# A change to a kernel

A Trainium2 kernel in raw Bass. Each change is traced through the code before it is run; then its result is given, and at the end why.

## The inputs

From the reference program:

~~~python
D_MODEL = 1024
BATCH = 1
SEQ = 512
DEPTH = 1
DEC_BATCH = 8
DEC_SEQ = 4
PAST_LEN = 512
PAGE_SIZE = 128
MIX_WIDTH = D_MODEL
HG_HEADS = 4
HG_DIM = (MIX_WIDTH // 2) // HG_HEADS
HG_WIDTH = HG_HEADS * HG_DIM
HG_CHUNK = 32
MB_HEADS = 8
MB_DIM = (MIX_WIDTH - HG_WIDTH) // MB_HEADS
MB_WIDTH = MB_HEADS * MB_DIM
MB_BLOCK = 256
MB_TOPK = 3
MB_QBLK = 64
IN_WIDTHS = (HG_WIDTH, HG_WIDTH, HG_WIDTH, HG_WIDTH, MB_WIDTH, MB_WIDTH, MB_WIDTH)
IN_PROJ = sum(IN_WIDTHS)
MEM_LEN = 256
XA_HEADS = 4
XA_DIM = D_MODEL // XA_HEADS
N_GROUPS = 4
EXP_PER_GROUP = 8
N_EXPERTS = N_GROUPS * EXP_PER_GROUP
EXP_TOPK = 2
D_EXPERT = D_MODEL
MOE_BLK = 128
RMS_EPS = 1e-6
kernel_name = 'hymba_hgrn2_moba_hmoe_step'
~~~

The reference program's inputs, by name, type and shape:

~~~text
x_prompt: float32 [1, 512, 1024]
x_sample: float32 [8, 4, 1024]
state_hgrn: float32 [1, 8, 4, 128, 128]
cache_moba_k: float32 [1, 40, 128, 8, 64]
cache_moba_v: float32 [1, 40, 128, 8, 64]
cache_mem_k: float32 [1, 8, 256, 4, 256]
cache_mem_v: float32 [1, 8, 256, 4, 256]
page_table: int32 [8, 4]
mem_prompt: float32 [1, 256, 1024]
g_mix: float32 [1, 1024]
w_in: float32 [1, 1024, 3584]
hg_lb: float32 [2, 512]
hg_norm: float32 [1, 128]
w_out: float32 [1, 1024, 1024]
g_cross: float32 [1, 1024]
g_mem: float32 [1, 1024]
w_xq: float32 [1, 1024, 1024]
w_xk: float32 [1, 1024, 1024]
w_xv: float32 [1, 1024, 1024]
w_xo: float32 [1, 1024, 1024]
g_ffn: float32 [1, 1024]
w_grp: float32 [1, 1024, 4]
b_grp: float32 [1, 4]
w_exp: float32 [1, 1024, 32]
b_exp: float32 [1, 32]
w1: float32 [1, 32, 1024, 1024]
w3: float32 [1, 32, 1024, 1024]
w2: float32 [1, 32, 1024, 1024]
g_final: float32 [1024]
~~~

## The kernel

This version passes the check below. Parts that the changes do not touch are left out, as marked.

~~~python
from contextlib import ExitStack
import numpy as np
import concourse.bass as bass
from concourse import mybir
F32 = mybir.dt.float32
U32 = mybir.dt.uint32
I32 = mybir.dt.int32
ACT = mybir.ActivationFunctionType
ALU = mybir.AluOpType
AX = mybir.AxisListType.X
P = 128
D = 1024
KC = D // P
SEQ = 512
NT = SEQ // P
NB, NQ = 8, 4
NS = NB * NQ
TOK = SEQ + NS
TILES = [(i, P) for i in range(NT)] + [(NT, NS)]
HG, HD = 4, 128
CH, SUB = 32, 8
NCH = SEQ // CH
MB, MD = 8, 64
PAGE, NPG, NPHYS = 128, 4, 40
# ... lines 25 to 28 left out
NE = NG * EPG
# ... lines 30 to 35 left out
def constants():
# ... lines 37 to 43 left out
    for j in range(1, CH // SUB):
        for ch in range(NCH):
            s0 = (ch % (P // CH)) * CH
# ... lines 47 to 49 left out
    ms = (r[:, None] // NQ == r[None] // NQ) & (r[:, None] <= r[None])
# ... lines 51 to 81 left out
WBLOCKS = [("w_in", IN[n], n) for n in ("mk", "hf", "hq", "mq", "mv", "hg", "hi")] + \
          [("w_xk", 0, "xk0"), ("w_xk", 1, "xk1"), ("w_xv", 0, "xv0"), ("w_xv", 1, "xv1"),
           ("w_out", 0, "o0"), ("w_out", 1, "o1"), ("w_xq", 0, "xq0"), ("w_xq", 1, "xq1"),
# ... lines 85 to 90 stand in the diff
    jobs = []
    def add(eng, *name):
        jobs.append((name, eng))
    def turned(what, tiles):
        for i, _ in tiles:
            add("A", what, i, 0)
            add("V", what, i, 1)
    def all_of(eng, what, numbers=range(5)):
        for n in numbers:
            add(eng, what, n)
# ... lines 101 to 128 left out
    for p in range(MB // 2 + 1):
# ... lines 130 to 134 left out
        if p < MB // 2:
# ... lines 136 to 140 left out
            if p == 2:
                for c in range(4):
                    add("AV"[c % 2], "memKT", c)
# ... lines 144 to 192 stand in the diff
                add("A", "XS", h, i)
# ... lines 194 to 214 left out
    for n, i in enumerate(LAST_HALF):
        if n:
            add("V", "rank", n - 1)
        turned("h3T", [(i, 0)])
        add("V", "logit", i)
# ... lines 220 to 225 stand in the diff
        self.psum = psum
        self.jobs = plan_jobs()
        self.number, self.rank, seen = {}, {}, {"A": 0, "V": 0}
# ... lines 229 to 235 left out
        self.emptied = {"A": sem("act_emptied"), "V": sem("dve_emptied")}
    def bank(self, *name):
        return self.psum[BANKS[self.number[name] % RING]]
    def wait_filled(self, eng, *name):
        eng.wait_ge(self.filled, self.number[name] + 1)
    def wait_emptied(self, eng, *name):
        who = self.jobs[self.number[name]][1]
        eng.wait_ge(self.emptied[who], self.rank[name] + 1)
    def wait_free(self, pe, *name):
        n = self.number[name] - RING
        if n >= 0:
            self.wait_emptied(pe, *self.jobs[n][0])
    def fills(self, ins, *name):
        ins.then_inc(self.filled, 1)
    def empties(self, ins, *name):
        ins.then_inc(self.emptied[self.jobs[self.number[name]][1]], 1)
class Steps:
    def __init__(self, sem):
        self.sem, self.n = sem, 0
# ... lines 255 to 260 left out
def step_kernel(nc, a):
    with ExitStack() as ctx:
        def sb(name, shape, dt=F32):
            return ctx.enter_context(nc.sbuf_tensor(name, shape, dt))
        def sem(name):
            return ctx.enter_context(nc.semaphore(name))
        ring = sb("ring", [P, 12, 2, D])
        r_x = sb("r_x", [P, 5 * D])
        r_h = sb("r_h", [P, KC * TOK])
        r_mix = sb("r_mix", [P, KC * TOK])
        r_c = sb("r_c", [P, 16 * TOK])
# ... lines 272 to 277 left out
        gcol = sb("gcol", [P, 2, KC])
        mvs = sb("mvs", [NS, 512])
        srows = sb("srows", [P, P])
        before = sb("before", [P, P])
        ones = sb("ones", [P, P])
# ... lines 283 to 305 left out
        psum_t = ctx.enter_context(nc.psum_tensor("psum", [P, 8, 512], F32))
        psum = [psum_t[:, n, :] for n in range(8)]
        tok_rows = nc.dram_tensor("tok_rows", [TOK, D], F32, kind="Internal").ap()
        out_rows = nc.dram_tensor("out_rows", [NBLK * CAP, D], F32, kind="Internal").ap()
        def part(buf, at, *shape):
            n = int(np.prod(shape))
            v = buf[:, at:at + n]
            if len(shape) == 1:
                return v
            names = "abcd"[:len(shape)]
            kw = {c: s for c, s in zip(names[1:], shape[1:])}
            return v.rearrange(f"p ({' '.join(names)}) -> p {' '.join(names)}", **kw)
# ... lines 318 to 324 left out
        xr = part(r_x, 0, 5, D)
        hT = part(r_h, 0, KC, TOK)
        mixT = part(r_mix, 0, KC, TOK)
        hn = [part(r_c, D * n, D) for n in range(2)]
        qh = part(r_c, 0, HG, TOK)
# ... lines 330 to 334 left out
        mv = part(flat, TAIL + 4096, NT, 512)
# ... lines 336 to 351 left out
        state = part(r_x, 2048, 6, HG, HD)
        kdn = part(r_h, 0, NT, HG, HD)
# ... lines 354 to 360 stand in the diff
              for n in range(2)]
        kbuf = [part(r_h, 0, NPG, 512), part(r_c, 8 * TOK, NPG, 512), part(flat, TAIL + 4096, NPG, 512)]
# ... lines 363 to 370 left out
        memx = part(flat, KV + 6144, MT, D)
        memT = part(r_h, 4 * TOK, KC, MEM)
# ... lines 373 to 378 stand in the diff
        xpt = [part(r_h, 2048 + 1024 * n, MT, SEQ) for n in range(2)]
        xkbuf = [part(flat, TAIL + 2048 * n, MT, D) for n in range(3)]
# ... lines 381 to 411 left out
        ms, cs = (rt[name].rearrange("p (n e) -> p n e", n=5) for name in ("ms", "cs"))
# ... lines 413 to 415 left out
        xT = part(r_c, 2048, KC, P)
# ... lines 417 to 423 left out
        J = Banks(nc, psum, sem)
# ... lines 425 to 428 left out
        w_in = [sem(f"wslot{n}_in") for n in range(2)]
        w_first_in = sem("first_half_of_mk_in")
        mem_in = sem("mem_in")
        s0_in = sem("s0_in")
        k_in = [sem(f"k{n}_in") for n in range(3)]
# ... lines 434 to 440 stand in the diff
        exped = sem("exped")
# ... lines 442 to 445 left out
        qkx_done = sem("qx_and_vhx_done")
# ... lines 447 to 453 left out
        scaled, wr_done = sem("row_scales"), sem("router_weights_scaled")
# ... lines 455 to 461 stand in the diff
        wm_in = [sem(f"moe_w{r}_in") for r in range(6)]
        wm_odd_in = [sem(f"moe_odd_w{r}_in") for r in range(2)]
        up_used, down_used = sem("moe_up_weights_used"), sem("moe_down_weights_used")
        xg_in = sem("xg_in")
        xt_full, xt_free = sem("xt_full"), sem("xt_free")
# ... lines 467 to 481 left out
        x_rows = a["x_prompt"].rearrange("b (i p) d -> p (b i) d", p=P)
        x_samp = a["x_sample"].rearrange("b t d -> (b t) d")
        y_rows = a["y_prompt"].rearrange("b (i p) d -> p (b i) d", p=P)
        y_samp = a["y_sample"].rearrange("b t d -> (b t) d")
        def rows(i):
            return P if i < NT else NS
        def tok(i):
            return slice(P * i, P * i + rows(i))
# ... lines 490 to 496 stand in the diff
            last[f"xo{n}"] = ("x2", n, (NT, LAST_HALF[-1])[n])
# ... lines 498 to 514 left out
        def _(sp):
# ... lines 516 to 520 left out
            def weights(tag):
                n = WPOS[tag]
                name, col, _ = WBLOCKS[n]
                if n >= 2:
                    J.wait_filled(sp, *last[WBLOCKS[n - 2][2]])
                src = a[name][0].rearrange("(k p) n -> p k n", p=P)[:, :, 512 * col:512 * (col + 1)]
                if tag == "mk":
                    sp.dma_start(wslot[n % 2][:, 0:KC // 2, :], src[:, 0:KC // 2, :]).then_inc(w_first_in, 16)
# ... lines 529 to 536 stand in the diff
                    sp.dma_start(xvbuf[b % 4], a["cache_mem_v"][0][b].rearrange("(m p) h d -> p m (h d)", p=P))\
                        .then_inc(xv_in, 16)
            def key_pages(b):
                load_pages(sp, pages, kbuf[b % 3], "cache_moba_k", b, k_in[b % 3])
# ... lines 541 to 550 left out
            key_pages(1)
# ... lines 552 to 567 stand in the diff
                weights(tag)
# ... lines 569 to 577 left out
            for half in range(2):
                J.wait_filled(sp, *last[f"xo{half}"])
# ... lines 580 to 585 stand in the diff
                    sp.wait_ge(up_used, 4 * b + (4 * n + r - 7))
# ... lines 587 to 624 left out
        def _(pool):
# ... lines 626 to 643 left out
            for k in range(NE // XBLK):
                pool.dma_start(out_rows[XBLK * CAP * k:XBLK * CAP * (k + 1), :].rearrange("(p r) (c d) -> p (r c) d", p=P, d=P),
                               zeros[:, :].unsqueeze(1).to_broadcast([P, n, P])).then_inc(zeros_out, 16)
            pool.dma_start(gain[:, :], a["g_mem"].to_broadcast([P, D])).then_inc(gain_in, 16)
            pool.dma_start(memx, a["mem_prompt"].rearrange("b (i p) d -> p (b i) d", p=P)).then_inc(mem_in, 16)
# ... lines 649 to 663 stand in the diff
            pool.dma_start(rt["bias"][:, 0:NG], a["b_grp"].to_broadcast([P, NG])).then_inc(rtw_in, 16)
            pool.dma_start(rt["bias"][:, 8:40], a["b_exp"].to_broadcast([P, NE])).then_inc(rtw_in, 16)
# ... lines 666 to 715 left out
        def _(act):
# ... lines 717 to 723 left out
            def norm_root(n, src, junk=None):
                r = src.shape[0]
                rstd_root(n, src, D, hn[n % 2][0:r, :] if junk is None else junk)
# ... lines 727 to 730 left out
            def sample_rows(*what):
                evac(srows[:, :], *what, "rows", view=lambda s: s[:, 0:P])
            def turned(what, i):
                evac(hT[:, 0:4, tok(i)], what, i, 0,
                     view=lambda s: s.rearrange("p (k t) -> p k t", k=4)[:, :, 0:rows(i)])
# ... lines 736 to 856 left out
            def turn_heads(i):
                evac(mixT[:, 0:HG, tok(i)], "hgT", i,
                     view=lambda s: s[:, 0:HG * rows(i)].rearrange("p (h t) -> p h t", h=HG))
            def probs(p, n):
                act.wait_ge(s_share, 2 * NT * p + n + 1)
                x = pb[n % 2][n // 2]
                act.activation(x, x, ACT.Copy, scale=stat[:, 3, n:n + 1]).then_inc(s_prob, 1)
            def mem_evac(n, i):
                dst = memv[:, i, 512 * (n % 2):512 * (n % 2 + 1)] if n >= 2 else memk[n][:, i, :]
                evac(dst, "mem", n, i)
            def keys_out(n):
# ... lines 868 to 874 stand in the diff
                        J.wait_filled(act, "OT", (g - 2) // 2)
# ... lines 876 to 903 left out
            act.dma_start(a["hg_prompt"][0, 0].rearrange("h k v -> k h v"), state[:, NCH % 6, :, :]).then_inc(out_s, 16)
            pair_out(MB // 2 - 1)
            J.wait_emptied(act, "o", NT - 1)
            act.activation(hy0[:, 0:NT, :], hss[:, 0:NT, :], ACT.Abs_reciprocal_sqrt, scale=1.0 / HD, bias=EPS).then_inc(o_root, 1)
# ... lines 908 to 921 stand in the diff
                act.activation(sx, sx, ACT.Exp, bias=stat[:, 1, 0:1], accum_out=stat[:, 2, 0:1]).then_inc(ss_exp, 1)
            def sample_probs(g):
                if g:
                    J.wait_filled(act, "Os", g - 1)
                evac(ptS, "Pt", g, view=lambda s: s.rearrange("p (j n) -> p j n", j=NPG))
            def sample_out(g):
                if g:
# ... lines 929 to 958 stand in the diff
                if c < 4:
                    ins = act.activation(qT[:, 4 * half + c, 0:SEQ], s, ACT.Copy, scale=XD ** -0.5)
                else:
# ... lines 962 to 972 stand in the diff
# ... lines 973 to 1013 left out
            for n, i in enumerate(LAST_HALF):
# ... lines 1015 to 1026 left out
                act.dma_start(tok_rows[P * i:P * i + rows(i), :], row).then_inc(rows_out[n % 2], 16)
            act.wait_ge(r_exp_in, 1)
            act.activation(rt["ge"], rt["ge"], ACT.Exp).then_inc(r_exp, 1)
# ... lines 1030 to 1037 stand in the diff
                act.wait_ge(up_used, 8 * j + 4 * (c + 1))
                if reused(j, c):
                    act.wait_ge(up_free, 2 * j + (c - 1))
                act.activation(he[u], psum[2 + 2 * u], ACT.Exp, scale=-1.0).then_inc(up_exp, 1)
# ... lines 1042 to 1079 left out
            with act.If(n_ov > 0):
                with act.Fori(NE // 2, NBLK // 2) as j:
                    with act.If(2 * j - NE < n_ov):
# ... lines 1083 to 1088 left out
                        act.activation(nt[0:1, 3, bass.ds(j - NE // 2, 1)], ss[0:1, 0:1], ACT.Copy).then_inc(late_stored, 1)
            act.activation(nt[0:1, 3, 21:22], ss[0:1, 0:1], ACT.Copy).then_inc(moe_done, 1)
            act.activation(nt[0:1, 3, 20:21], ss[0:1, 0:1], ACT.Abs_reciprocal_sqrt)
            for i, r in TILES:
                act.wait_ge(xr_new, i + 1)
                rstd_root(17 + i, xr[0:r, i, :], D, yg[i][0][0:r, :])
# ... lines 1095 to 1102 stand in the diff
            def v(ins):
                st.did(ins)
                st.settle(dve)
# ... lines 1106 to 1114 left out
            def norm_scale(n, src, out):
                r = src.shape[0]
                dve.wait_ge(rooted, n + 1)
                y = refined(y0[0:r, n:n + 1], ss[0:r, n:n + 1], D, [nt[0:r, k, n:n + 1] for k in range(3)], 1)
                dve.scalar_tensor_tensor(out=out, in0=src, scalar=y, in1=gain[0:r, :], op0=ALU.mult, op1=ALU.mult)\
                    .then_inc(normed, 1)
            def turned(what, i):
                evac(hT[:, 4:8, tok(i)], what, i, 1,
                     view=lambda s: s.rearrange("p (k t) -> p k t", k=4)[:, :, 0:rows(i)])
# ... lines 1124 to 1283 left out
            def sample_heads_normed():
                dve.wait_ge(o_root, 2)
                y = refined(hy0[:, NT, 0:1], hss[:, NT, 0:1], HD, [hnt[:, k, NT, 0:1] for k in range(3)], 1)
                dve.tensor_scalar(ghs, ghs, y, None, ALU.mult).then_inc(heads_done, 1)
# ... lines 1288 to 1296 left out
            def pair_scores(p):
                for n in range(2 * NT):
# ... lines 1299 to 1308 left out
                    softmax_stats(x, n, s_max)
# ... lines 1310 to 1333 stand in the diff
                ins = dve.tensor_tensor(vhx[n], vhs.unsqueeze(1).to_broadcast([P, 4, HD]),
                                        bsel[:, 4 * n:4 * n + 4].unsqueeze(2).to_broadcast([P, 4, HD]), ALU.mult)
            ins.then_inc(qkx_done, 1)
            heads_normed()
            gate_applied(NT)
            def sample_states(n):
                half, h = n // HG, n % HG
                J.wait_filled(dve, "Us", n)
                for b in range(4 * half, 4 * half + 4):
                    ins = dve.scalar_tensor_tensor(out=s0[:, b, h, :], in0=s0[:, b, h, :],
                                                   scalar=dl[:, h, NCH + b:NCH + b + 1],
                                                   in1=J.bank("Us", n)[:, HD * (b % 4):HD * (b % 4 + 1)],
                                                   op0=ALU.mult, op1=ALU.add)
                J.empties(ins, "Us", n)
            def keys_turned(b):
                if b >= 2:
                    dve.wait_ge(sc_full, b // 2)
                for c in (1, 3):
                    evac(kT[b % 2][:, c, :], "KT", b, c)
            def sample_probs(g):
# ... lines 1354 to 1364 left out
            def new_probs_turned(g):
                if g:
                    J.wait_filled(dve, "Os", g - 1)
                evac(ptn[0:NS, :], "Ptn", g, view=lambda s: s[0:NS, 0:P])
            def out_turned(g):
                J.wait_filled(dve, "OsT", g)
                s = J.bank("OsT", g).rearrange("p (c b m) -> p c b m", c=4, b=4)
                for h in range(MB):
                    rr = slice(64 * (h % 2), 64 * (h % 2) + 64)
# ... lines 1374 to 1401 stand in the diff
                if i < NT:
# ... lines 1403 to 1408 left out
            def first_half(what, meanwhile):
                for i, _ in TILES:
# ... lines 1411 to 1436 stand in the diff
                        J.wait_filled(dve, "XS", h, i2)
# ... lines 1438 to 1440 left out
                if h:
# ... lines 1442 to 1449 stand in the diff
                        J.wait_emptied(dve, "XS", h, i2)
# ... lines 1451 to 1551 left out
            def rows_placed(n):
                i = LAST_HALF[n]
                r = rows(i)
                J.wait_filled(dve, "rank", n)
# ... lines 1556 to 1566 stand in the diff
            v(dve.memset(part(early, 0, 576), 0.0))
            v(dve.memset(cs[:, 0, :], 0.0))
# ... lines 1569 to 1571 left out
            dve.tensor_tensor(wr, wr, gcol[:, 0, :].unsqueeze(2).to_broadcast([P, KC, 40]), ALU.mult).then_inc(wr_done, 1)
# ... lines 1573 to 1581 left out
                    gate_inputs(n)
# ... lines 1583 to 1590 stand in the diff
            i = LAST_HALF[NT]
# ... lines 1592 to 1595 left out
            v(dve.tensor_tensor(big, R["cnt"].unsqueeze(2).to_broadcast([P, NE, 8]),
                                steps[:, :].unsqueeze(1).to_broadcast([P, NE, 8]), ALU.is_gt))
# ... lines 1598 to 1634 left out
            def overflow_routed():
# ... lines 1636 to 1642 left out
                dve.tensor_scalar(table[:, NE // 2:NBLK // 2], psum[7][:, 0:XBLK // 2], float(NONE), None, ALU.add)\
# ... lines 1644 to 1651 stand in the diff
                step = 6 * j + 3 * c
# ... lines 1653 to 1656 left out
                dve.tensor_tensor(he[u], he[u], psum[2 + 2 * u], ALU.mult).then_inc(dve_moe, 1)
# ... lines 1658 to 1695 left out
        def _(pe):
            def turn(what, i, n, ready, rows_src=None):
# ... lines 1698 to 1707 left out
            def weights(tag):
                n = WPOS[tag]
                pe.wait_ge(w_in[n % 2], 16 * (n // 2 + 1))
                return wslot[n % 2]
            def quarters(s, i, w, lhs):
                for k in range(KC):
                    for n in range(4):
# ... lines 1715 to 1724 stand in the diff
                    s = J.bank(what, *key, c)
# ... lines 1726 to 1732 left out
            def rows_of(name, i, w, lhs, inside={}):
# ... lines 1734 to 1810 left out
            def turn_heads(i):
                pe.wait_ge(heads_done, i + 1)
                J.wait_free(pe, "hgT", i)
                if i == NT:
                    J.fills(pe.transpose(J.bank("hgT", i)[:, 0:P], ghs, ident[:, :]), "hgT", i)
                    return
                for h in range(HG):
                    ins = pe.transpose(J.bank("hgT", i)[:, P * h:P * (h + 1)], gh[:, i, HD * h:HD * (h + 1)], ident[:, :])
                J.fills(ins, "hgT", i)
# ... lines 1820 to 1909 left out
            pe.wait_ge(qkx_done, 1)
            s = J.bank("o", NT)
            pe.matmul(s[:, 0:HD], atts[:, :], vhs, start=True, stop=False, skip_group_check=True)
            for b in range(NB):
                for h in range(HG):
# ... lines 1915 to 1923 stand in the diff
                    J.fills(pe.matmul(J.bank("Us", n), kds[rr, :], vhx[half][rr, :, :], start=True, stop=True,
                                      tile_position=(NS * h, 0)), "Us", n)
            def keys_turned(b):
                pe.wait_ge(k_in[b % 3], 16 * NPG * (b // 3 + 1))
                for c in range(4):
                    J.wait_free(pe, "KT", b, c)
                    for j in range(NPG):
                        ins = pe.transpose(J.bank("KT", b, c)[:, P * j:P * (j + 1)], kbuf[b % 3][:, j, P * c:P * (c + 1)],
                                           ident[:, :])
                    J.fills(ins, "KT", b, c)
# ... lines 1934 to 1951 left out
            def probs_turned(g):
# ... lines 1953 to 1972 left out
            def out_turned(g):
                J.wait_free(pe, "OsT", g)
                J.wait_emptied(pe, "Os", g)
# ... lines 1976 to 2008 stand in the diff
                    if i == NT:
                        J.wait_emptied(pe, *samples)
# ... lines 2011 to 2029 stand in the diff
            J.wait_emptied(pe, "memKT", 3)
# ... lines 2031 to 2080 left out
            def mem_out(g):
                J.wait_emptied(pe, "XPt", g)
                pe.wait_ge(xv_in, 16 * 4 * (g + 1))
                for half in range(2):
                    J.wait_free(pe, "XOs", g, half)
                    for j in range(MT):
                        for b in range(4):
                            ins = pe.matmul(J.bank("XOs", g, half)[32 * b:32 * b + 32, :], xptS[:, j, 32 * b:32 * b + 32],
                                            xvbuf[b][:, j, 512 * half:512 * (half + 1)], start=(j == 0), stop=(j == MT - 1),
                                            skip_group_check=True)
# ... lines 2091 to 2138 left out
            def ranks(n):
                r = rows(LAST_HALF[n])
                J.wait_free(pe, "rank", n)
                pe.wait_ge(picked, n + 1)
                s = J.bank("rank", n)
# ... lines 2144 to 2153 stand in the diff
                for k in range(2):
# ... lines 2155 to 2172 left out
            ranked_and_turned(NT)
# ... lines 2174 to 2182 stand in the diff
            def rows_turned(j):
# ... lines 2184 to 2285 left out
~~~

## The check

Each version is built for the chip and then run in the instruction-level simulator with its race detector on. The run must end, and the outputs must be finite and agree with the reference within bounds. A version can fail by a data race, a semaphore race, a deadlock, NaN or inf, wrong values, a read of memory that it has not written, or a refusal by the build. The simulator fills memory that was never written with NaN and refuses most reads of bytes that still belong to an earlier tile. The race detector takes semaphore waits and drains, with what follows from them, as order. Queue order serves between TensorE's matmuls and transposes, except in the row-tile case below; on another engine it does not order a compute instruction's write after an earlier compute instruction's read, whatever the distance. It also counts as data races, when nothing orders them, two engines on one PSUM bank and 32-partition quadrant, reads included; two matmuls from different row tiles of one tiling mode into one bank and quadrant; and two Pool instructions in which different Q7 cores both read or both write the same 16 partitions, the cores being counted from each operand's start partition. A wait on an engine's compute instruction covers its earlier compute instructions. Most reads of SBUF or PSUM bytes last written under another tensor's name are refused, padding included.

## Change 1, to the kernel above

~~~diff
--- before.py
+++ after.py
@@ -85,6 +85,7 @@
            ("w_xo", 0, "xo0"), ("w_xo", 1, "xo1")]
 WPOS = {n: i for i, (_, _, n) in enumerate(WBLOCKS)}
 LAST_HALF = [NT] + list(range(NT))
+X1_HALF = [0, 1, 2, 3, NT]
 BANKS = (0, 1, 2, 3, 4, 5, 7)
 RING = len(BANKS)
 def plan_jobs():
@@ -144,49 +145,61 @@
             mem_job(p, 1)
             add("A", "o", p)
     add("A", "o", NT)
-    def keys_turned(what, b):
+    def keys_turned(what, b, engines="AVAV"):
         for c in range(4):
-            add("AV"[c % 2], what, b, c)
-    keys_turned("KT", 0)
+            add(engines[c], what, b, c)
+    all_of("V", "Us", range(4))
+    keys_turned("KT", 0, "AAAA")
+    all_of("V", "Us", range(4, 8))
+    keys_turned("KT", 1)
     all_of("A", "hgT", range(NT))
-    keys_turned("KT", 1)
+    add("V", "x1", 0, 0)
+    keys_turned("KT", 2)
+    add("V", "x1", 0, 1)
     add("A", "hgT", NT)
-    all_of("V", "Us", (0, 1))
-    keys_turned("KT", 2)
-    all_of("V", "Us", (2, 3))
     keys_turned("KT", 3)
     add("V", "Sn", 0)
-    all_of("V", "Us", (4, 5))
+    add("V", "x1", 0, 2)
     keys_turned("KT", 4)
-    all_of("V", "Us", (6, 7))
-    keys_turned("KT", 5)
     add("A", "Pt", 0)
     add("V", "Ptn", 0)
+    keys_turned("KT", 5)
     add("A", "Os", 0)
+    add("V", "x1", 0, 3)
     keys_turned("KT", 6)
     add("V", "OsT", 0)
     keys_turned("KT", 7)
     add("V", "Sn", 1)
+    add("V", "x1", 1, 0)
     add("A", "Pt", 1)
     add("V", "Ptn", 1)
+    add("V", "x1", 1, 1)
     add("A", "Os", 1)
+    turned("h2T", [(0, 0)])
+    add("V", "OsT", 1)
+    add("V", "x1", 1, 2)
+    turned("h2T", [(1, 0)])
+    add("V", "x1", 0, NT)
+    add("V", "x1", 1, 3)
+    turned("h2T", [(2, 0)])
+    add("V", "x1", 1, NT)
+    turned("h2T", [(3, 0)])
     def first_half(what, samples):
         for i, _ in TILES:
             add("V", what, 0, i)
             if i == 0:
                 for name in samples:
                     add("V", *name)
-    first_half("x1", [("OsT", 1)])
-    for n, i in enumerate(LAST_HALF):
-        add("V", "x1", 1, i)
-        if n >= 2:
-            turned("h2T", [(LAST_HALF[n - 2], 0)])
-    for n in (NT - 1, NT):
-        turned("h2T", [(LAST_HALF[n], 0)])
-    for half in range(2):
-        add("A", "xq", half, "rows")
-        for c in range(5):
-            add("AV"[c % 2], "xq", half, c)
+    add("A", "xq", 0, 0)
+    add("V", "xq", 0, 1)
+    turned("h2T", [(NT, 0)])
+    add("A", "xq", 0, 2)
+    add("A", "xq", 0, "rows")
+    add("V", "xq", 0, 3)
+    add("A", "xq", 0, 4)
+    add("A", "xq", 1, "rows")
+    for c in range(5):
+        add("AV"[c % 2], "xq", 1, c)
     for h in range(XH + 1):
         if h < XH:
             for i in range(2):
@@ -220,6 +233,7 @@
         if n < NT:
             add("V", "x2", 1, LAST_HALF[n + 1])
     add("V", "rank", NT)
+    add("V", "counts")
     return jobs
 class Banks:
     def __init__(self, nc, psum, sem):
@@ -354,7 +368,7 @@
         osq = part(r_mix, 0, 512)
         s0 = part(r_x, 0, NB, HG, HD)
         vhx = [part(r_c, (12 + n) * TOK, 4, HD) for n in range(2)]
-        qx = part(r_x, 4096, HG, NB * NS)
+        qx = part(r_mix, 512, HG, NB * NS)
         PACKED = P * NT * (NT + 1) // 2
         pb = [[part(flat, KV + PACKED * n + P * i * (i + 1) // 2, P * (i + 1)) for i in range(NT)] for n in range(2)]
         pt = [[part(flat, KV + PACKED * (3 + n) - P * (NT - k) * (NT - k + 1) // 2, SEQ - P * k) for k in range(NT)]
@@ -373,6 +387,7 @@
         memk = [part(r_mix, 512, MT, 512), part(flat, KV + 5120, MT, 512)]
         memv = part(r_c, 4 * TOK, MT, D)
         memkT = part(flat, KV + 6144, KC, MEM)
+        hnx = [part(r_c, 8 * TOK + D * n, D) for n in range(2)]
         qT = part(r_mix, 0, KC, TOK)
         oT = part(r_c, 8 * TOK, KC, TOK)
         xp = [part(r_h, 1024 * n, NT, MEM) for n in range(2)]
@@ -434,7 +449,7 @@
         v_in = sem("v_in")
         xk_in = [sem(f"xk{n}_in") for n in range(3)]
         xv_in = sem("xv_in")
-        xr_in = sem("xr_in")
+        xr_in = [sem(f"xr{n}_in") for n in range(2)]
         rtw_in = sem("router_weights_in")
         rooted = sem("rooted")
         normed = sem("normed")
@@ -455,7 +470,9 @@
         picked, placed, tabled, routed = sem("picked"), sem("placed"), sem("tabled"), sem("routed")
         ov_placed, ov_tabled, ov_routed = sem("overflow_placed"), sem("overflow_tabled"), sem("overflow_routed")
         stored_ids = sem("store_indices")
-        out_mk, out_mv, out_s, out_mem, out_s0 = (sem(f"out_{n}") for n in ("mk", "mv", "s", "mem", "s0"))
+        out_mk, out_mv, out_s, out_memv = (sem(f"out_{n}") for n in ("mk", "mv", "s", "memv"))
+        out_memk = [sem(f"out_memk{n}") for n in range(2)]
+        out_s0 = [sem(f"out_s0_{n}") for n in range(2)]
         rows_out = [sem(f"rows{n}_out") for n in range(2)]
         zeros_out = sem("zeros_out")
         a_step, v_step, p_step = sem("act_step"), sem("dve_step"), sem("pool_step")
@@ -490,7 +507,7 @@
         last = {"hf": ("hf", 4), "hq": ("hq", 4), "mk": ("mk", 4), "mq": ("mq", 4), "mv": ("mv", 4),
                 "hi": ("hi", 4), "hg": ("hg", 4)}
         for n in range(2):
-            last[f"o{n}"] = ("x1", n, (NT, LAST_HALF[-1])[n])
+            last[f"o{n}"] = ("x1", n, NT)
             last[f"xk{n}"] = ("mem", n, 1)
             last[f"xv{n}"] = ("mem", 2 + n, 1)
             last[f"xq{n}"] = ("xq", n, 4)
@@ -529,8 +546,8 @@
                     sp.dma_start(wslot[n % 2][:, KC // 2:, :], src[:, KC // 2:, :]).then_inc(w_in[n % 2], 16)
                     return
                 sp.dma_start(wslot[n % 2], src).then_inc(w_in[n % 2], 16)
-            def value_pages(g):
-                for b in range(4 * g, 4 * g + 4):
+            def value_pages(*batches):
+                for b in batches:
                     load_pages(sp, pages, vbuf[b % 4], "cache_moba_v", b, v_in)
             def mem_values(batches):
                 for b in batches:
@@ -552,16 +569,23 @@
             J.wait_filled(sp, "OT", 3)
             sp.wait_ge(out_mv, 32)
             key_pages(2)
-            for b in range(3, 8):
+            sp.wait_ge(s0_in, 16)
+            value_pages(3)
+            sp.wait_ge(out_memk[1], 16)
+            value_pages(2)
+            J.wait_filled(sp, "KT", 0, 3)
+            key_pages(3)
+            J.wait_filled(sp, "KT", 1, 3)
+            key_pages(4)
+            J.wait_filled(sp, "hgT", NT - 1)
+            value_pages(0, 1)
+            for b in (5, 6, 7):
                 J.wait_filled(sp, "KT", b - 3, 3)
                 key_pages(b)
-                if b == 4:
-                    J.wait_filled(sp, "hgT", NT - 1)
-                    sp.wait_ge(out_mem, 32)
-                    value_pages(0)
+                if b == 6:
+                    weights("o1")
             J.wait_filled(sp, "Os", 0)
-            value_pages(1)
-            weights("o1")
+            value_pages(4, 5, 6, 7)
             J.wait_filled(sp, "Os", 1)
             mem_values(range(3))
             for tag in ("xq0", "xq1", "xo0", "xo1"):
@@ -580,6 +604,8 @@
                 r = WPOS[f"xo{half}"] % 2
                 sp.dma_start(moe_place(r, 0), moe_chunk(r, 0)).then_inc(wm_in[r], 16)
             J.wait_filled(sp, "logit", LAST_HALF[-1])
+            sp.wait_ge(rows_out[0], 48)
+            sp.wait_ge(rows_out[1], 32)
             sp.dma_start(moe_place(0, 1), moe_chunk(0, 1)).then_inc(moe_in(0, 1), 16)
             def first_weights(b, n, u, expert):
                 for r in range(2):
@@ -649,15 +675,17 @@
             J.wait_filled(pool, "o", NT - 1)
             J.wait_emptied(pool, "U", NCH - 1)
             pool.dma_start(s0, a["state_hgrn"][0].rearrange("b h k v -> k b h v")).then_inc(s0_in, 16)
-            J.wait_emptied(pool, "Us", 7)
-            pool.dma_start(a["hg_sample"][0].rearrange("b h k v -> k b h v"), s0).then_inc(out_s0, 16)
             pool.wait_ge(normed, 7)
             pool.dma_start(gain[:, :], a["g_cross"].to_broadcast([P, D])).then_inc(gain_in, 16)
-            J.wait_filled(pool, "KT", NB - 1, 3)
-            pool.wait_ge(out_s0, 16)
-            pool.wait_ge(v_in, 16 * NPG * NB)
-            pool.dma_start(xr[:, 0:NT, :], x_rows).then_inc(xr_in, 16)
-            pool.dma_start(xr[0:NS, NT, :], x_samp).then_inc(xr_in, 16)
+            states_out = a["hg_sample"][0].rearrange("b h k v -> k b h v")
+            for n in range(2):
+                J.wait_emptied(pool, "Us", 4 * n + 3)
+                pool.dma_start(states_out[:, 4 * n:4 * n + 4], s0[:, 4 * n:4 * n + 4]).then_inc(out_s0[n], 16)
+            for n in range(2):
+                pool.wait_ge(out_s0[n], 16)
+                pool.dma_start(xr[:, 2 * n:2 * n + 2, :], x_rows[:, 2 * n:2 * n + 2, :]).then_inc(xr_in[n], 16)
+            pool.wait_ge(out_s, 16)
+            pool.dma_start(xr[0:NS, NT, :], x_samp).then_inc(xr_in[1], 16)
             J.wait_filled(pool, "Os", 1)
             pool.dma_start(wr[:, :, 0:NG], a["w_grp"][0].rearrange("(k p) n -> p k n", p=P)).then_inc(rtw_in, 16)
             pool.dma_start(wr[:, :, 8:40], a["w_exp"][0].rearrange("(k p) n -> p k n", p=P)).then_inc(rtw_in, 16)
@@ -868,7 +896,7 @@
                 for i in range(MT):
                     J.wait_emptied(act, "mem", n, i)
                 out = a["xk_prompt"][0, 0].rearrange("(i p) h d -> p i (h d)", p=P)[:, :, 512 * n:512 * (n + 1)]
-                act.dma_start(out, memk[n]).then_inc(out_mem, 16)
+                act.dma_start(out, memk[n]).then_inc(out_memk[n], 16)
             def probs_turned_of(g):
                 for k in range(NT):
                     if g >= 2:
@@ -908,14 +936,13 @@
             head_squares(NT)
             J.wait_emptied(act, "o", NT)
             act.activation(hy0[:, NT, 0:1], hss[:, NT, 0:1], ACT.Abs_reciprocal_sqrt, scale=1.0 / HD, bias=EPS).then_inc(o_root, 1)
-            act.wait_ge(out_mem, 16)
             J.wait_emptied(act, "mem", 2, 1)
             J.wait_emptied(act, "mem", 3, 1)
-            act.dma_start(a["xv_prompt"][0, 0].rearrange("(i p) h d -> p i (h d)", p=P), memv).then_inc(out_mem, 16)
+            act.dma_start(a["xv_prompt"][0, 0].rearrange("(i p) h d -> p i (h d)", p=P), memv).then_inc(out_memv, 16)
             def keys_turned(b):
                 if b >= 2:
                     act.wait_ge(sc_full, b // 2)
-                for c in (0, 2):
+                for c in (range(4) if b == 0 else (0, 2)):
                     evac(kT[b % 2][:, c, :], "KT", b, c)
             def sample_exps(g):
                 act.wait_ge(ss_max, g + 1)
@@ -929,30 +956,33 @@
                     J.wait_filled(act, "OsT", g - 1)
                 evac(osb, "Os", g)
             keys_turned(0)
+            keys_turned(1)
             for i in range(NT):
                 turn_heads(i)
-            keys_turned(1)
+            keys_turned(2)
             turn_heads(NT)
-            keys_turned(2)
             keys_turned(3)
             sample_exps(0)
             keys_turned(4)
+            sample_probs(0)
             keys_turned(5)
-            sample_probs(0)
             sample_out(0)
             keys_turned(6)
             keys_turned(7)
             sample_exps(1)
             sample_probs(1)
+            def cross_norm_root(n):
+                i = X1_HALF[n]
+                J.wait_emptied(act, "x1", 1, i)
+                norm_root(7 + n, xr[0:rows(i), i, :], hnx[n % 2][0:rows(i), :])
+            cross_norm_root(0)
+            cross_norm_root(1)
             sample_out(1)
-            for n, i in enumerate(LAST_HALF):
-                if n >= 2:
-                    turned("h2T", LAST_HALF[n - 2])
-                    J.wait_filled(act, "h2T", LAST_HALF[n - 2], 1)
-                J.wait_emptied(act, "x1", 1, i)
-                norm_root(7 + n, xr[0:rows(i), i, :])
-            for i in LAST_HALF[3:]:
-                turned("h2T", i)
+            for n in range(2, 5):
+                turned("h2T", X1_HALF[n - 2])
+                J.wait_filled(act, "h2T", X1_HALF[n - 2], 1)
+                cross_norm_root(n)
+            turned("h2T", X1_HALF[3])
             def scaled_q(half, c):
                 J.wait_filled(act, "xq", half, c)
                 s = J.bank("xq", half, c)
@@ -962,11 +992,14 @@
                     ins = act.activation(qT[:, 4 * half:4 * half + 4, SEQ:TOK],
                                          s[:, 0:128].rearrange("p (c t) -> p c t", c=4), ACT.Copy, scale=XD ** -0.5)
                 J.empties(ins, "xq", half, c)
-            for half in range(2):
-                sample_rows("xq", half)
-                for c in (0, 2, 4):
-                    scaled_q(half, c)
-            act.wait_ge(out_mem, 48)
+            scaled_q(0, 0)
+            turned("h2T", NT)
+            scaled_q(0, 2)
+            sample_rows("xq", 0)
+            scaled_q(0, 4)
+            sample_rows("xq", 1)
+            for c in (0, 2, 4):
+                scaled_q(1, c)
             for h in range(XH + 1):
                 if h < XH:
                     for i2 in range(2):
@@ -1030,8 +1063,8 @@
             act.activation(rt["ex"], rt["ex"], ACT.Exp).then_inc(r_exp, 1)
             def rows_turned(j):
                 act.wait_ge(xt_full, j + 1)
-                for k in range(4):
-                    ins = act.activation(xT[:, 4 + k, :], psum[1][:, P * k:P * (k + 1)], ACT.Copy, scale=gcol[:, 1, 4 + k:5 + k])
+                for k in range(5, KC):
+                    ins = act.activation(xT[:, k, :], psum[1][:, P * (k - 4):P * (k - 3)], ACT.Copy, scale=gcol[:, 1, k:k + 1])
                 ins.then_inc(xt_free, 1)
             def gate_exp(j, c):
                 u = c % 2
@@ -1095,8 +1128,11 @@
             act.wait_ge(out_mk, 32)
             act.wait_ge(out_mv, 32)
             act.wait_ge(out_s, 16)
-            act.wait_ge(out_mem, 48)
-            act.wait_ge(out_s0, 16)
+            act.wait_ge(out_memk[0], 16)
+            act.wait_ge(out_memk[1], 16)
+            act.wait_ge(out_memv, 16)
+            act.wait_ge(out_s0[0], 16)
+            act.wait_ge(out_s0[1], 16)
         @block.vector
         def _(dve):
             st = Steps(v_step)
@@ -1310,24 +1346,27 @@
                     if n:
                         share(p, n - 1)
                 share(p, 2 * NT - 1)
+            def sample_hgrn_queries_apart():
+                J.wait_filled(dve, "memKT", 3)
+                dve.wait_ge(out_memk[0], 16)
+                v(dve.memset(qx, 0.0))
+                for h in range(HG):
+                    q = qh[:, h, SEQ:TOK]
+                    dve.tensor_copy(qx[:, h, 0:252].rearrange("p (b m) -> p b m", m=36)[:, :, 0:NQ],
+                                    q[:, 0:NS - NQ].rearrange("p (b t) -> p b t", t=NQ))
+                    ins = dve.tensor_copy(qx[:, h, 252:256], q[:, NS - NQ:NS])
+                ins.then_inc(qkx_done, 1)
             for p in range(MB // 2):
                 pair_scores(p)
                 for c in range(P // CH):
                     new_state(p * (P // CH) + c)
+                if p == 3:
+                    sample_hgrn_queries_apart()
                 if p == 2:
                     for c in (1, 3):
                         evac(memkT[:, 2 * c:2 * c + 2, :], "memKT", c, view=lambda s: s.rearrange("p (k t) -> p k t", k=2))
                 mem_evac(p, 1)
                 gate_applied(p)
-            J.wait_filled(dve, "o", NT - 1)
-            dve.wait_ge(out_s, 16)
-            v(dve.memset(qx, 0.0))
-            for h in range(HG):
-                q = qh[:, h, SEQ:TOK]
-                dve.tensor_copy(qx[:, h, 0:252].rearrange("p (b m) -> p b m", m=36)[:, :, 0:NQ],
-                                q[:, 0:NS - NQ].rearrange("p (b t) -> p b t", t=NQ))
-                ins = dve.tensor_copy(qx[:, h, 252:256], q[:, NS - NQ:NS])
-            ins.then_inc(qkx_done, 1)
             J.wait_filled(dve, "S", MB - 1, NT - 1)
             J.wait_emptied(dve, "hi", NT)
             for n in range(2):
@@ -1374,28 +1413,6 @@
                     ins = dve.tensor_copy(mixT[rr, 4 + h // 2, SEQ + 16 * g:SEQ + 16 * (g + 1)]
                                           .rearrange("p (b t) -> p b t", b=4), s[rr, h // 2, :, NQ * h:NQ * (h + 1)])
                 J.empties(ins, "OsT", g)
-            keys_turned(0)
-            keys_turned(1)
-            sample_heads_normed()
-            sample_states(0)
-            sample_states(1)
-            keys_turned(2)
-            sample_states(2)
-            sample_states(3)
-            keys_turned(3)
-            sample_probs(0)
-            sample_states(4)
-            sample_states(5)
-            keys_turned(4)
-            sample_states(6)
-            sample_states(7)
-            keys_turned(5)
-            new_probs_turned(0)
-            keys_turned(6)
-            out_turned(0)
-            keys_turned(7)
-            sample_probs(1)
-            new_probs_turned(1)
             def add_rows(tag, half, i):
                 J.wait_filled(dve, tag, half, i)
                 x = xr[0:rows(i), i, 512 * half:512 * (half + 1)]
@@ -1411,26 +1428,56 @@
                     add_rows(what, 0, i)
                     if i == 0:
                         meanwhile()
-            def norm(n):
-                i = LAST_HALF[n]
-                norm_scale(7 + n, xr[0:rows(i), i, :], hn[(7 + n) % 2][0:rows(i), :])
-            dve.wait_ge(xr_in, 32)
+            def cross_norm(n):
+                i = X1_HALF[n]
+                norm_scale(7 + n, xr[0:rows(i), i, :], hnx[n % 2][0:rows(i), :])
+            for n in range(4):
+                sample_states(n)
+            for n in range(4, 8):
+                sample_states(n)
+            keys_turned(1)
+            dve.wait_ge(xr_in[0], 16)
+            add_rows("x1", 0, 0)
+            keys_turned(2)
+            add_rows("x1", 0, 1)
+            sample_heads_normed()
+            keys_turned(3)
+            sample_probs(0)
+            dve.wait_ge(xr_in[1], 32)
+            add_rows("x1", 0, 2)
+            keys_turned(4)
+            new_probs_turned(0)
+            keys_turned(5)
+            add_rows("x1", 0, 3)
+            keys_turned(6)
+            out_turned(0)
+            keys_turned(7)
+            sample_probs(1)
+            add_rows("x1", 1, 0)
+            new_probs_turned(1)
+            add_rows("x1", 1, 1)
             dve.wait_ge(gain_in, 32)
-            first_half("x1", lambda: out_turned(1))
-            for n, i in enumerate(LAST_HALF):
-                add_rows("x1", 1, i)
-                if n:
-                    norm(n - 1)
-                if n >= 2:
-                    turned("h2T", LAST_HALF[n - 2])
-            norm(NT)
-            for n in (NT - 1, NT):
-                turned("h2T", LAST_HALF[n])
+            cross_norm(0)
+            turned("h2T", 0)
+            cross_norm(1)
+            out_turned(1)
+            add_rows("x1", 1, 2)
+            turned("h2T", 1)
+            cross_norm(2)
+            add_rows("x1", 0, NT)
+            add_rows("x1", 1, 3)
+            turned("h2T", 2)
+            cross_norm(3)
+            add_rows("x1", 1, NT)
+            turned("h2T", 3)
+            cross_norm(4)
             for half in range(2):
                 for c in (1, 3):
                     J.wait_filled(dve, "xq", half, c)
                     J.empties(dve.tensor_scalar(qT[:, 4 * half + c, 0:SEQ], J.bank("xq", half, c), XD ** -0.5, None,
                                                 ALU.mult), "xq", half, c)
+                    if half == 0 and c == 1:
+                        turned("h2T", NT)
             for h in range(XH + 1):
                 if h < XH:
                     for i2 in range(2):
@@ -1442,8 +1489,6 @@
                     for k in range(MT):
                         if h >= 3:
                             J.wait_filled(dve, "XOT", h - 3, 1)
-                        if h == 1:
-                            dve.wait_ge(out_mem, 48)
                         evac(xpt[(h - 1) % 2][:, k, :], "XPT", h - 1, k)
                 if h < XH:
                     for i2 in range(2):
@@ -1556,11 +1601,8 @@
                 mrk = R["mrk"][0:r, :].rearrange("p (k e) -> p k e", k=2)
                 ins = dve.tensor_tensor(mrk, m[0:r, :, i, :], J.bank("rank", n)[0:r, 0:NE].unsqueeze(1)
                                         .to_broadcast([r, 2, NE]), ALU.mult)
-                if n < NT:
-                    J.empties(ins, "rank", n)
-                    J.wait_emptied(dve, "rank", n)
-                else:
-                    v(ins)
+                J.empties(ins, "rank", n)
+                J.wait_emptied(dve, "rank", n)
                 v(dve.tensor_reduce(rk[0:r, :, i], mrk, AX, ALU.add))
                 dve.tensor_tensor(ohr[0:r, n, :, :], lists(r, CAP), rk[0:r, :, i].unsqueeze(2).to_broadcast([r, 2, CAP]),
                                   ALU.is_equal).then_inc(placed, 1)
@@ -1583,8 +1625,9 @@
             rows_placed(NT)
             dve.wait_ge(tabled, 1)
             dve.tensor_scalar(table[:, 0:NE // 2], psum[6][:, 0:NE // 2], float(NONE), None, ALU.add).then_inc(routed, 1)
-            J.empties(dve.tensor_copy(R["cnt"], J.bank("rank", NT)[:, NE:2 * NE]), "rank", NT)
-            J.wait_emptied(dve, "rank", NT)
+            J.wait_filled(dve, "counts")
+            J.empties(dve.tensor_copy(R["cnt"], J.bank("counts")[:, 0:NE]), "counts")
+            J.wait_emptied(dve, "counts")
             v(dve.tensor_tensor(stmp, store[:, NE:2 * NE], R["cnt"], ALU.is_ge))
             dve.scalar_tensor_tensor(out=sidx, in0=stmp, scalar=float(NONE), in1=store[:, 0:NE], op0=ALU.mult, op1=ALU.add)\
                 .then_inc(stored_ids, 1)
@@ -1644,8 +1687,8 @@
                     .then_inc(ov_routed, 1)
             def rows_turned(j):
                 dve.wait_ge(xt_full, j + 1)
-                dve.tensor_tensor(xT[:, 0:4, :], psum[0].rearrange("p (k t) -> p k t", k=4),
-                                  gcol[:, 1, 0:4].unsqueeze(2).to_broadcast([P, 4, P]), ALU.mult).then_inc(xt_free, 1)
+                five = psum_t[:, 0:2, :].rearrange("p b n -> p (b n)")[:, 0:5 * P].rearrange("p (k t) -> p k t", k=5)
+                dve.tensor_tensor(xT[:, 0:5, :], five, gcol[:, 1, 0:5].unsqueeze(2).to_broadcast([P, 5, P]), ALU.mult)                    .then_inc(xt_free, 1)
             def gated_product(j, c):
                 u = c % 2
                 dve.wait_ge(up_exp, 2 * j + (c + 1))
@@ -1715,10 +1758,10 @@
                         ins = pe.matmul(s[NS * n:NS * (n + 1), 0:P], lhs[:, k, tok(i)], w[:, k, P * n:P * (n + 1)],
                                         start=(k == 0), stop=(k == KC - 1), skip_group_check=True)
                 return ins
-            def features_out(what, *key, chunks=range(5)):
+            def features_out(what, *key, chunks=range(5), rows_at=0):
                 w = weights(what if not key else f"xq{key[0]}")
                 for c in chunks:
-                    if c == 0:
+                    if c == rows_at:
                         J.wait_free(pe, what, *key, "rows")
                         J.fills(quarters(J.bank(what, *key, "rows"), NT, w, hT), what, *key, "rows")
                     J.wait_free(pe, what, *key, c)
@@ -1915,9 +1958,9 @@
                     ins = pe.matmul(s[NS * h:NS * (h + 1), 0:HD], qx[:, h, NS * b:NS * (b + 1)], s0[:, b, h, :],
                                     start=False, stop=(b == NB - 1), skip_group_check=True)
             J.fills(ins, "o", NT)
-            def sample_states(n0):
+            def sample_states(numbers):
                 pe.wait_ge(qkx_done, 2)
-                for n in (n0, n0 + 1):
+                for n in numbers:
                     half, h = n // HG, n % HG
                     rr = slice(NS * h, NS * (h + 1))
                     J.wait_free(pe, "Us", n)
@@ -1976,33 +2019,54 @@
                 for c in range(4):
                     ins = pe.transpose(J.bank("OsT", g)[:, P * c:P * (c + 1)], osb[:, P * c:P * (c + 1)], ident[:, :])
                 J.fills(ins, "OsT", g)
+            def rows_summed(half, i):
+                rows_of(("x1", half, i), i, weights(f"o{half}"), mixT)
+            def cross_turn(n):
+                turn("h2T", X1_HALF[n], 7 + n, 8 + n, hnx[n % 2])
+            sample_states(range(4))
             keys_turned(0)
+            sample_states(range(4, 8))
+            keys_turned(1)
             for i in range(NT):
                 turn_heads(i)
-            keys_turned(1)
-            turn_heads(NT)
-            sample_states(0)
+            J.wait_emptied(pe, "OT", NT - 1)
+            J.wait_emptied(pe, "hgT", NT - 1)
+            rows_summed(0, 0)
             keys_turned(2)
             pe.wait_ge(qx_done, 1)
             scores(0)
-            sample_states(2)
+            rows_summed(0, 1)
+            turn_heads(NT)
             keys_turned(3)
             scores(2)
             new_scores(0)
-            sample_states(4)
+            rows_summed(0, 2)
             keys_turned(4)
-            sample_states(6)
+            probs_turned(0)
             keys_turned(5)
-            probs_turned(0)
             sample_out(0)
+            rows_summed(0, 3)
             keys_turned(6)
             out_turned(0)
             scores(4)
             keys_turned(7)
             scores(6)
             new_scores(1)
+            rows_summed(1, 0)
             probs_turned(1)
+            rows_summed(1, 1)
             sample_out(1)
+            cross_turn(0)
+            out_turned(1)
+            rows_summed(1, 2)
+            cross_turn(1)
+            J.wait_emptied(pe, "hgT", NT)
+            J.wait_emptied(pe, "OsT", 1)
+            rows_summed(0, NT)
+            rows_summed(1, 3)
+            cross_turn(2)
+            rows_summed(1, NT)
+            cross_turn(3)
             def first_half(what, wtag, lhs, meanwhile, samples):
                 w = weights(f"{wtag}0")
                 for i, _ in TILES:
@@ -2011,19 +2075,15 @@
                     rows_of((what, 0, i), i, w, lhs)
                     if i == 0:
                         meanwhile()
-            J.wait_emptied(pe, "OsT", 0)
-            first_half("x1", "o", mixT, lambda: out_turned(1), ("OsT", 1))
-            w = weights("o1")
-            for n, i in enumerate(LAST_HALF):
-                rows_of(("x1", 1, i), i, w, mixT)
-                if n >= 2:
-                    turn("h2T", LAST_HALF[n - 2], 7 + n - 2, 7 + n - 1)
-            for n in (NT - 1, NT):
-                turn("h2T", LAST_HALF[n], 7 + n, 8 + n)
-            J.wait_emptied(pe, "h2T", LAST_HALF[-1], 0)
-            J.wait_emptied(pe, "h2T", LAST_HALF[-1], 1)
-            for half in range(2):
-                features_out("xq", half)
+            J.wait_emptied(pe, "h2T", NT - 1, 0)
+            J.wait_emptied(pe, "h2T", NT - 1, 1)
+            features_out("xq", 0, chunks=(0, 1), rows_at=None)
+            cross_turn(4)
+            features_out("xq", 0, chunks=(2,), rows_at=None)
+            J.wait_emptied(pe, "h2T", NT, 0)
+            J.wait_emptied(pe, "h2T", NT, 1)
+            features_out("xq", 0, chunks=(3, 4), rows_at=3)
+            features_out("xq", 1)
             for c in range(5):
                 J.wait_emptied(pe, "xq", 1, c)
             J.wait_emptied(pe, "memKT", 2)
@@ -2144,10 +2204,12 @@
                 ins = pe.matmul(s[0:r, 0:NE], before[0:r, 0:r], ms[0:r, n, :], start=True, stop=(n == 0), skip_group_check=True)
                 if n:
                     ins = pe.matmul(s[0:r, 0:NE], ones[:, 0:r], cs[:, n - 1, :], start=False, stop=True, skip_group_check=True)
-                if n == NT:
-                    pe.matmul(s[:, NE:2 * NE], ones[:, :], cs[:, n - 1, :], start=False, stop=False, skip_group_check=True)
-                    ins = pe.matmul(s[:, NE:2 * NE], ones[:, :], ms[:, n, :], start=False, stop=True, skip_group_check=True)
                 J.fills(ins, "rank", n)
+            def counts():
+                J.wait_free(pe, "counts")
+                s = J.bank("counts")[:, 0:NE]
+                pe.matmul(s, ones[:, :], cs[:, NT - 1, :], start=True, stop=False)
+                J.fills(pe.matmul(s, ones[:, :], ms[:, NT, :], start=False, stop=True), "counts")
             def into_table(n):
                 r = rows(LAST_HALF[n])
                 pe.wait_ge(placed, n + 1)
@@ -2174,9 +2236,10 @@
             into_table(NT - 1)
             logit(NT)
             ranks(NT)
+            counts()
             into_table(NT)
             pe.wait_ge(routed, 1)
-            J.wait_emptied(pe, "rank", NT)
+            J.wait_emptied(pe, "counts")
             def every_fourth(src, k):
                 four = src[:, 4 * P * (k // 4):4 * P * (k // 4 + 1)]
                 return four.rearrange("t (p a) -> t a p", a=4)[:, k % 4, :]
~~~

### Trace

1. Hunks in order.
- `plan_jobs`: new `X1_HALF`, reordered Us/KT/hgT/x1/h2T/xq jobs, new job `counts`.
- `qx` moves to r_mix 512. `hnx` is new in r_c at 8*TOK.
- `xr_in`, `out_mem` and `out_s0` are split into several semaphores.
- SP: new order of value and key pages, `weights("o1")` earlier, rows_out waits added.
- Pool: s0 is stored in halves and xr loaded in halves.
- ACT: key turns, cross norms and xq evacuations reordered. MoE `rows_turned` now takes k 5..7.
- DVE: queries laid apart earlier, x1 adds interleaved, counts evacuated. MoE `rows_turned` takes k 0..4 from psum banks 0 and 1.
- PE: the same reordering, `rows_at`, `counts`.

2. Do the PE fills follow the job list? Jobs: Us 0-3, KT 0, Us 4-7, KT 1, hgT 0-3, x1(0,0), KT 2, x1(0,1), hgT NT, KT 3, Sn 0, x1(0,2), KT 4, Pt/Ptn 0, KT 5, Os 0, x1(0,3), KT 6, OsT 0, KT 7, Sn 1, x1(1,0), Pt/Ptn 1, x1(1,1), Os 1, h2T 0, OsT 1, x1(1,2), h2T 1, x1(0,NT), x1(1,3), h2T 2, x1(1,NT), h2T 3. PE issues exactly these. Then xq 0: c 0, c 1, h2T NT, c 2, "rows", c 3, c 4. PE gives `chunks=(0, 1)`, `cross_turn(4)`, `(2,)`, then `rows_at=3`. These agree.

3. Do the emptied ranks follow? DVE: Us 0-7, KT 1, x1(0,0), KT 2, x1(0,1), KT 3, Sn 0, x1(0,2), KT 4, Ptn 0, KT 5, x1(0,3), KT 6, OsT 0, KT 7, Sn 1, x1(1,0), Ptn 1, x1(1,1), h2T 0, OsT 1, x1(1,2), h2T 1, x1(0,NT), x1(1,3), h2T 2, x1(1,NT), h2T 3, xq c 1, h2T NT, xq c 3. These match the V jobs. ACT takes all four of KT 0 with `range(4) if b == 0`, matching "AAAA", and its order up to xq 1 rows matches as well.

4. Is there a cycle? ACT's `cross_norm_root(1)` waits for x1(1,1) emptied ahead of `sample_out(1)`. DVE reaches x1(1,1) after Ptn 1, which needs Os 0 and PE's `probs_turned(1)`, all issued before Os 1. PE fills x1(1,1) before `sample_out(1)`. `turn_heads(NT)` needs `sample_heads_normed`, which DVE runs after x1(0,1), and PE fills that first. KT 2 evacuation needs sc_full 1; PE runs `scores(0)` right after KT 2 and x1(0,1) only afterwards. No cycle appears in the printed lines.

5. Does the new `qx` collide? It covers r_mix 512 to 1536, which is memk[0] (MT*512 = 1024 floats). The DVE waits for `"memKT", 3` filled and `out_memk[0]` at 16 before the memset. hgT evacuations write mixT chunks 0-3 over it, but ACT waits for hgT filled, which PE issues after the "o" NT matmuls. Closed by PE order and that wait.

6. xr against s0 and state in r_x: the first s0 half is 4*512 = 2048 floats, which is xr rows 0 and 1; the load waits for `out_s0[0]`. Rows 2 and 3 wait for `out_s0[1]`. Row NT covers 4096 to 5120, inside state (2048 to 5120), and waits for `out_s` 16. DVE waits for xr_in[0] 16 and xr_in[1] 32, both full totals, so the shared semaphore is unambiguous.

7. `hnx` covers r_c 4352 to 6400, where kbuf[1] lies. Its last user is b = 7, and ACT has passed the wait for `"Pt", 1` filled, which PE fills after all of KT 7, before `cross_norm_root(0)`. It is free of overlap with the vhx at 6528.

8. `counts`: its first matmul has `start=True` in its own ring bank, and DVE waits for `"counts"` filled before the copy. Rank NT is now emptied through the same branch as the others. Ranks agree.

9. MoE `rows_turned`. Does each engine keep its own bank? PE signals `xt_full`; both consumers wait for `xt_full, j + 1`. DVE reads `psum_t[:, 0:2, :]` flattened, `[:, 0:5 * P]`, which is columns 0 to 639: 512 in bank 0 and 128 in bank 1. ACT reads, for k = 5, 6, 7, `psum[1][:, P * (k - 4):P * (k - 3)]`: columns 128-255, 256-383 and 384-511 of bank 1. The values are right: k = 4 is bank 1 columns 0-127, and xT[:, 0:5] and xT[:, 5:8] are disjoint.

10. Is there any order between those two reads? DVE's wait is `dve.wait_ge(xt_full, j + 1)` and ACT's is `act.wait_ge(xt_full, j + 1)`; each increments `xt_free` only afterwards and neither waits for the other. For j = 0 both become ready on the same increment. Both span all 128 partitions, so every quadrant of bank 1 is shared. Before the change DVE kept to `psum[0]` and ACT to `psum[1]`. The Trainium skill's PSUM page states that two different engines on one bank and quadrant collide, reads against reads and disjoint columns included. The check counts it likewise, so disjoint columns do not close it.

11. Is the two-bank operand itself legal? The Trainium skill's advanced details page says one instruction may read several PSUM banks on trn2, and the tensor_tensor has only one PSUM tensor input (gcol is SBUF). The build has no printed reason to refuse.

12. Remaining places: SP's added waits for rows_out 48 and 32 equal three and two row stores (n = 0, 2, 4 and 1, 3), all of which ACT issues. `last["o1"]` is now x1(1,NT), filled last of half 1. Both hold.

13. Weighing: the reordered attention section closes everywhere it is visible. The MoE transposed-row evacuation puts DVE and ACT on PSUM bank 1 with no order between them, on every block j and every schedule. The forecast is a data race reported as a PSUM bank conflict, with no earlier failure visible.

Verdict before the run: it fails with a data race (chance of passing: 4 in 100).

### Result

The version failed with a data race.

~~~text
PsumBankConflict: PSUM bank conflict (core 0): Activation READ(psum) and the earlier DVE READ(psum) both use PSUM bank 1, partitions 0-31, and nothing orders them: the earlier instruction is DVE instruction #784 and engine Activation is only synchronized with DVE instructions through #764.
Prior Instruction I-3795 : DVE TensorTensor wait:S[xt_full]>=1 out=[dt.float32@r_c_set+2048:[[8704, 128], [1, 640]]] in=[dt.float32@psum_set:[[4096, 128], [1, 640]], dt.float32@gcol_set+8:[[16, 128], [1, 5], [0, 128]]] op=AluOpType.mult  update:S[xt_free]++1
Current Instruction I-2118 : ACT Activation wait:S[xt_full]>=1 out=[dt.float32@r_c_set+2688:[[8704, 128], [1, 128]]] in=[dt.float32@psum_set+640:[[4096, 128], [1, 128]], 0, dt.float32@gcol_set+13:[[16, 128], [1, 1]], 0] func=ActivationFunctionType.Copy 
~~~

## Trying a fix

Steps 9 and 10 found it: DVE #784 reads 640 columns from `psum_set`, ending in bank 1, while ACT's k = 5 read starts at +640; ACT is synchronized only through #764. Splitting at the bank edge, four chunks each, needs no new wait between the engines.

~~~diff
--- before.py
+++ after.py
@@ -1064,5 +1064,5 @@
             def rows_turned(j):
                 act.wait_ge(xt_full, j + 1)
-                for k in range(5, KC):
+                for k in range(4, KC):
                     ins = act.activation(xT[:, k, :], psum[1][:, P * (k - 4):P * (k - 3)], ACT.Copy, scale=gcol[:, 1, k:k + 1])
                 ins.then_inc(xt_free, 1)
@@ -1688,6 +1688,6 @@
             def rows_turned(j):
                 dve.wait_ge(xt_full, j + 1)
-                five = psum_t[:, 0:2, :].rearrange("p b n -> p (b n)")[:, 0:5 * P].rearrange("p (k t) -> p k t", k=5)
-                dve.tensor_tensor(xT[:, 0:5, :], five, gcol[:, 1, 0:5].unsqueeze(2).to_broadcast([P, 5, P]), ALU.mult)                    .then_inc(xt_free, 1)
+                dve.tensor_tensor(xT[:, 0:4, :], psum[0].rearrange("p (k t) -> p k t", k=4),
+                                  gcol[:, 1, 0:4].unsqueeze(2).to_broadcast([P, 4, P]), ALU.mult).then_inc(xt_free, 1)
             def gated_product(j, c):
                 u = c % 2
~~~

DVE reads only bank 0 and ACT only bank 1, so the two reads after `xt_full` share no bank. Chunks 0 to 3 and 4 to 7 still cover `xT` once, and each engine still increments `xt_free` once per block, so no count moves. The reordered attention, cross and `counts` parts stay as changed. The remaining risk is a second fault reported only later; the printed code after this point differs little from the passing version. Chance of passing: 92 in 100.

The patched version passed the check.

The run confirms that the bank split ends the conflict and that the rest of change 1 passes; the patched version was not run on a chip. The patch cures the fault and adds no order. It gives up one part of the change, the move of the fifth chunk (k = 4) to the DVE, and leaves the two reads free to overlap. The two hunks were tested only together.

## Why change 1 failed

The rule goes by bank and 32-partition quadrant, disjoint columns and pure reads included; it stands in the stated check and on the Trainium skill's PSUM page. Before the change the shared wait on `xt_full` was enough, because the DVE read only `psum[0]` and ACT only `psum[1]`.

The hazard is real on a chip when the two reads overlap in time: that page reports ScalarE reads against VectorE reads as raising `PSUM_COLLISION`, with mostly wrong data for the colliding readers.

The trace in hindsight. The forecast was right, and step 10 decided it, on the column arithmetic of step 9. The patched version, which differs from the failing one only in the two `rows_turned` functions, settles the closures of steps 2 to 8 and 12 for the check. Step 4 rested on printed lines, with the bodies of `probs_turned` and `scores` left out; step 9 took PE's write of the banks from left-out lines.

To carry over. When work on PSUM is moved between engines, convert each operand's columns to banks of 512 fp32 and check that two engines' accesses with no order between them share no bank and quadrant, disjoint columns and pure reads included. A wait of both engines on the same semaphore does not order one against the other.
